# A change to a kernel

A Trainium2 kernel in raw Bass for eight cores. Each change is traced through the code before it is run; then its result is given, and at the end why.

## The inputs

From the reference program:

~~~python
D_MODEL = 1024
BATCH = 8
SEQ = 2048
DEPTH = 1
DEC_BATCH = 32
DEC_SEQ = 32
PAST_LEN = 4096
CHUNK = 64
D_CONV = D_MODEL
D_POOL = D_MODEL
CONV_W = 3
POOL_WINDOWS = (2, 4, 8, 16)
N_POOL_GROUPS = len(POOL_WINDOWS)
POOL_GW = D_POOL // N_POOL_GROUPS
POOL_HIST = max(POOL_WINDOWS) - 1
PLE_DIM = 256
N_IN_COLS = 4 * D_CONV + 2 * D_POOL + 2 * D_MODEL
EPS = 1e-6
kernel_name = "gated_conv_pool_streaming_encoder_step"
def setup_inputs(seed: int = 0) -> dict:
    key = jax.random.key(seed)
    ks = jax.random.split(key, 20)
    f32 = jnp.float32
    nrm = lambda k, shape, scale: jax.random.normal(k, shape, f32) * scale
    return {
        "x_prompt": nrm(ks[0], (BATCH, SEQ, D_MODEL), 1.0),
        "x_sample": nrm(ks[1], (DEC_BATCH, DEC_SEQ, D_MODEL), 1.0),
        "p_prompt": nrm(ks[2], (DEPTH, BATCH, SEQ, PLE_DIM), 1.0),
        "p_sample": nrm(ks[3], (DEPTH, DEC_BATCH, DEC_SEQ, PLE_DIM), 1.0),
        "cache_conv": nrm(ks[4], (DEPTH, DEC_BATCH, CONV_W - 1, D_CONV), 1.0),
        "state_pool": nrm(ks[5], (DEPTH, DEC_BATCH, POOL_HIST, D_POOL), 1.0),
        "g_pre": 1.0 + nrm(ks[6], (DEPTH, D_MODEL), 0.05),
        "w_in": nrm(ks[7], (DEPTH, D_MODEL, N_IN_COLS), D_MODEL ** -0.5),
        "conv_w": nrm(ks[8], (DEPTH, CONV_W, D_CONV), CONV_W ** -0.5),
        "conv_b": nrm(ks[9], (DEPTH, D_CONV), 0.02),
        "w_grp": nrm(ks[10], (DEPTH, N_POOL_GROUPS, POOL_GW, POOL_GW), POOL_GW ** -0.5),
        "pool_scale": 1.0 + nrm(ks[11], (DEPTH, D_POOL), 0.05),
        "w_a_out": nrm(ks[12], (DEPTH, D_CONV, D_MODEL), D_CONV ** -0.5),
        "w_b_out": nrm(ks[13], (DEPTH, D_POOL, D_MODEL), D_POOL ** -0.5),
        "w_o": nrm(ks[14], (DEPTH, D_MODEL, D_MODEL), D_MODEL ** -0.5),
        "g_post": 1.0 + nrm(ks[15], (DEPTH, D_MODEL), 0.05),
        "w_ple": nrm(ks[16], (DEPTH, PLE_DIM, D_MODEL), PLE_DIM ** -0.5),
        "w_pgate": nrm(ks[17], (DEPTH, D_MODEL, D_MODEL), D_MODEL ** -0.5),
    }
~~~

## The kernel

This version passes the check below. Parts that the changes do not touch are left out, as marked.

~~~python
from contextlib import ExitStack
import numpy as np
import concourse.bass as bass
import concourse.mybir as mybir
from concourse.bass_utils import run_bass_kernel_spmd
F32 = mybir.dt.float32
BF16 = mybir.dt.bfloat16
AF = mybir.ActivationFunctionType
ALU = mybir.AluOpType
ENGS = ('pe', 'act', 'dve', 'pool', 'sp')
N_CORES = 8
D = 1024
EPS = 1e-6
WINS = (2, 4, 8, 16)
S_XA, S_BA, S_CA, S_ZA, S_XB, S_ZB, S_GA, S_GB = range(8)
SECS = (S_XA, S_CA, S_BA, S_ZA, S_ZB)
LAT = 0.12
DMA_RATE = 0.30
DMA_LEAD = 1.3
SW_LEAD = 2.3
DMA_START = 2.6
DMA_TAIL = 0.7
MM = 0.2157
def mm_us(n):
    return n / 2400.0 + 0.0025
def act_us(n, ptrs=0):
    return 0.19 + n / 1200.0 + 0.09 * ptrs
def dve_us(n):
    return 0.16 + n / 960.0
def chain_us(n):
    return 0.31 + n / 960.0
def pool_us(n):
    return 0.25 + n * 0.00205
class Region:
    __slots__ = ('name', 'lastw', 'since')
    def __init__(self, name):
        self.name = name
        self.lastw = []
        self.since = []
class Slot:
    __slots__ = ('ap', 'gate', 'owner', 'past', 'name')
    def __init__(self, ap, name, gate=()):
        self.ap = ap
        self.name = name
        self.gate = list(gate)
        self.owner = None
        self.past = []
class Buf:
    __slots__ = ('pools', 'slot', 'left', 'every', 'reg')
    def __init__(self, pools, name):
        self.pools = pools
        self.slot = None
        self.left = 0
        self.every = []
        self.reg = Region(name)
    @property
    def ap(self):
        return self.slot.ap
class Op:
    __slots__ = ('eng', 'emit', 'dur', 'key', 'deps', 'opens', 'bufs', 'dma', 'sem', 'users', 'missing',
                 'ready', 'done', 'at', 'clk', 'know', 'waits', 'tag', 'seq', 'hold', 'out')
class Plan:
    def __init__(self):
        self.all = []
        self.now = 0.0
        self.seqs = {}
        self.filler = None
        self.filler_until = 0.0
    def op(self, eng, emit, dur, key, ins=(), outs=(), opens=(), dma=None, sem=None, after=(), tag='', seq=None, hold=0.0, out=False):
        o = Op()
        o.eng, o.emit, o.dur, o.key, o.dma, o.sem, o.tag = eng, emit, dur, key, dma, sem, tag
        o.opens = list(opens)
        o.users, o.missing, o.ready, o.done, o.at = [], 0, 0.0, None, None
        o.clk, o.know, o.waits = None, None, None
        o.hold = hold
        o.out = out
        o.seq = None
        if seq is not None:
            o.seq = (seq, self.seqs.get(seq, 0))
            self.seqs[seq] = o.seq[1] + 1
        deps = {}
        for x in after:
            deps[id(x)] = x
        bufs = {}
        for x in list(ins) + list(outs) + o.opens:
            if isinstance(x, Buf):
                bufs[id(x)] = x
        for x in ins:
            g = x.reg if isinstance(x, Buf) else x
            assert g.lastw, g.name
            for y in g.lastw:
                deps[id(y)] = y
            g.since.append(o)
        for x in list(outs) + o.opens:
            g = x.reg if isinstance(x, Buf) else x
            for y in g.since + g.lastw:
                if y is not o:
                    deps[id(y)] = y
            g.lastw = [o]
            g.since = []
        deps.pop(id(o), None)
        o.deps = list(deps.values())
        o.bufs = list(bufs.values())
        for b in o.bufs:
            b.left += 1
            b.every.append(o)
        self.all.append(o)
        return o
    def schedule(self):
        for o in self.all:
            for y in o.deps:
                y.users.append(o)
            o.missing = len(o.deps)
        ready = {e: [] for e in ENGS}
        free = {'pe': 1.3, 'act': 1.3, 'dve': 1.1, 'pool': 1.0, 'sp': 0.3}
        order = {e: [] for e in ENGS}
        rings = {'sp': [], 'act': [], 'pool': []}
        events = []
        left = len(self.all)
        now = 0.0
        dma_t = 0.0
        def arrive(o):
            ready[o.eng].append(o)
            ready[o.eng].sort(key=lambda z: z.key)
        for o in self.all:
            if o.missing == 0:
                arrive(o)
        def finish(o, t):
            o.done = t
            for b in o.bufs:
                b.left -= 1
                if b.left == 0:
                    s = b.slot
                    s.owner = None
                    s.past = b.every
            for u in o.users:
                u.missing -= 1
                if u.missing == 0:
                    if u.hold:
                        events.append((now + u.hold, len(events), u, None))
                    else:
                        arrive(u)
        turn = {}
        def place(o):
            if o.seq is not None and o.seq[1] != turn.get(o.seq[0], 0):
                return False
            got = []
            for b in o.opens:
                if b.slot is not None:
                    continue
                pick = None
                for pool in b.pools:
                    for s in pool:
                        if s.owner is None and all(g.done is not None for g in s.gate):
                            if pick is None or (s.past[-1].at if s.past else -1.0) < (pick.past[-1].at if pick.past else -1.0):
                                pick = s
                    if pick is not None:
                        break
                if pick is None:
                    for b2, s in got:
                        s.owner = None
                        b2.slot = None
                    return False
                pick.owner = b
                b.slot = pick
                got.append((b, pick))
            for b, s in got:
                o.deps = o.deps + s.past + s.gate
                if o.dma is not None and o.sem is None:
                    o.sem = s.name
            if o.seq is not None:
                turn[o.seq[0]] = o.seq[1] + 1
            return True
        def ring_step(t):
            nonlocal dma_t
            while True:
                heads = [r for r in rings.values() if r and r[0][0] <= dma_t + 1e-9]
                nxt = [r[0][0] for r in rings.values() if r and r[0][0] > dma_t + 1e-9]
                if not heads:
                    if nxt and min(nxt) <= t:
                        dma_t = min(nxt)
                        continue
                    dma_t = t
                    return
                rate = DMA_RATE / len(heads)
                end = min([dma_t + r[0][1] / rate for r in heads] + nxt + [t])
                for r in heads:
                    r[0][1] -= rate * (end - dma_t)
                dma_t = end
                for r in heads:
                    if r[0][1] <= 1e-6:
                        o = r.pop(0)[2]
                        events.append((end + DMA_TAIL, len(events), o, False))
                if end >= t - 1e-12:
                    return
        def ring_next():
            heads = [r for r in rings.values() if r and r[0][0] <= dma_t + 1e-9]
            nxt = [r[0][0] for r in rings.values() if r and r[0][0] > dma_t + 1e-9]
            if heads:
                rate = DMA_RATE / len(heads)
                return min([dma_t + r[0][1] / rate for r in heads] + nxt)
            return min(nxt) if nxt else None
        while left:
            moved = True
            while moved:
                moved = False
                for e in ENGS:
                    if free[e] > now + 1e-9:
                        continue
                    for i, o in enumerate(ready[e][:40]):
                        if place(o):
                            ready[e].pop(i)
                            o.at = now
                            order[e].append(o)
                            free[e] = now + o.dur
                            if o.dma is None:
                                events.append((now + o.dur + LAT, len(events), o, True))
                            else:
                                rings[e].append([max(now + o.dur + (SW_LEAD if e == 'pool' else DMA_LEAD), DMA_START), o.dma, o])
                            left -= 1
                            moved = True
                            break
                    else:
                        if e == 'pe' and self.filler is not None and now < self.filler_until and self.filler_dep.done is not None:
                            o = self.op('pe', self.filler, 0.45 if now < 9.0 else 0.23, 1e6, after=[self.filler_dep], tag='fill')
                            self.all.pop()
                            o.at = now
                            order[e].append(o)
                            free[e] = now + o.dur
                            self.filler_buf.every.append(o)
                            events.append((now + o.dur + LAT, len(events), o, True))
                            moved = True
            times = [f for f in free.values() if f > now + 1e-9] + [ev[0] for ev in events if ev[0] > now + 1e-9]
            rn = ring_next()
            if rn is not None:
                times.append(max(rn, now + 1e-6))
            if not times:
                if left:
                    stuck = [(e, o.tag, o.key) for e in ENGS for o in ready[e][:6]]
                    raise RuntimeError(f"stuck at {now}: {stuck}")
                break
            now = min(times)
            ring_step(now)
            due = sorted([ev for ev in events if ev[0] <= now + 1e-9], key=lambda z: z[0:2])
            if due:
                events = [ev for ev in events if ev[0] > now + 1e-9]
                for t, _, o, how in due:
                    if how is None:
                        arrive(o)
                    else:
                        finish(o, t)
        self.order = order
        self.span = now
        every = [o for e in ENGS for o in order[e]]
        pos = {id(o): n for e in ENGS for n, o in enumerate(order[e])}
        every.sort(key=lambda o: (o.at, pos[id(o)]))
        cnt = {}
        known = {e: {} for e in ENGS}
        for o in every:
            kn = known[o.eng]
            o.waits = []
            ds = {}
            for y in o.deps:
                if y.eng == 'pe' and o.eng == 'pe':
                    continue
                c, v = y.clk
                if ds.get(c, (0, None))[0] < v:
                    ds[c] = (v, y)
            for v, y in sorted(ds.values(), key=lambda z: -z[1].at):
                c = y.clk[0]
                if kn.get(c, 0) >= v:
                    continue
                o.waits.append((c, v))
                for c2, v2 in y.know.items():
                    if kn.get(c2, 0) < v2:
                        kn[c2] = v2
                kn[c] = v
            if o.dma is None:
                c, inc = o.eng, 1
            else:
                c, inc = o.sem, 16
            cnt[c] = cnt.get(c, 0) + inc
            o.clk = (c, cnt[c])
            o.know = dict(kn)
        self.cnt = cnt
    def out_sems(self):
        last = {}
        for o in self.order['sp']:
            if o.out:
                last[o.sem] = o.at
        return sorted(last, key=last.get)
    def emit_all(self, nc, stack):
        sems = {c: stack.enter_context(nc.semaphore("s_" + c)) for c in self.cnt}
        block = stack.enter_context(nc.Block())
        names = {'pe': 'tensor', 'act': 'scalar', 'dve': 'vector', 'pool': 'gpsimd', 'sp': 'sync'}
        for eng in ENGS:
            def body(e, eng=eng):
                for o in self.order[eng]:
                    for c, v in o.waits:
                        e.wait_ge(sems[c], v)
                    sem = sems[o.clk[0]]
                    inc = 16 if o.dma is not None else 1
                    o.emit(e, lambda ins, sem=sem, inc=inc: ins.then_inc(sem, inc))
                if eng == 'sp':
                    for c in self.out_sems():
                        e.wait_ge(sems[c], self.cnt[c])
            blocks = {'pe': block.tensor, 'act': block.scalar, 'dve': block.vector, 'pool': block.gpsimd, 'sp': block.sync}
            blocks[eng](body)
class Blk:
    pass
def build_program():
    nc = bass.Bass("TRN2", target_bir_lowering=False)
    def din(name, shape):
        return nc.dram_tensor(name, shape, F32, kind="ExternalInput").ap()
    def dout(name, shape):
        return nc.dram_tensor(name, shape, F32, kind="ExternalOutput").ap()
# ... lines 317 to 332 left out
    wfold = nc.dram_tensor("wfold", [8 * 128, D], BF16, kind="Internal").ap()
    P = Plan()
    OP = P.op
    st = ExitStack()
    with st:
        def sb(name, shape, dt):
            return st.enter_context(nc.sbuf_tensor(name, shape, dt))
        def pool(name, n, shape, dt):
            return [Slot(sb(f"{name}{i}", shape, dt), f"{name}{i}") for i in range(n)]
# ... lines 342 to 368 left out
        def f32slots(t, n, name, gate=()):
            v = t[:].bitcast(F32)
            return [Slot(v[:, i * 1024:(i + 1) * 1024], f"{name}{i}", gate) for i in range(n)]
        banks = [Slot(st.enter_context(nc.psum_tensor(f"ps{b}", [128, 512], F32)), f"ps{b}") for b in range(8)]
# ... lines 373 to 389 left out
        R = {}
        def res(name):
            if name not in R:
                R[name] = Region(name)
            return R[name]
        def bank():
            return Buf([banks], "bank")
        idf = Buf([p_s], "idf")
        def f_idf(e, d):
            d(e.memset(idf.ap[:, 0:128], 1.0))
        OP('pool', f_idf, 0.2, -30.9, opens=[idf], tag='idf')
        def f_idf2(e, d):
            d(e.affine_select(out=idf.ap[:, 128:256], in_=idf.ap[:, 0:128], pattern=[[-1, 128]],
                              compare_op=ALU.is_equal, fill=0.0, base=0, channel_multiplier=1))
# ... lines 404 to 408 left out
        def f_c(e, d):
            e.memset(epsc[:], EPS)
            d(e.memset(mhalf[:], -0.5))
# ... lines 412 to 418 left out
        def warm(n):
            def f(e, d):
                ins = None
                for _ in range(n):
                    ins = e.matmul(wb.ap[:, 0:128], lhsT=ident_b[:], rhs=ident_b[:], start=True, stop=True)
                d(ins)
            return f
# ... lines 426 to 451 left out
        def hreg(tl):
            return res(f"h_{tl.gi}")
        def areg(name, j, k):
            return res(f"{name}_{j}_{k.half}_{k.b}")
        T0 = 11.0
        PU = 6 * 8 * MM
        SU = 6 * 8 * mm_us(128)
# ... lines 459 to 466 left out
        def norm(tl, key, key_load, pe_tr, load_after=(), hbs=None, hold=0.0, loaded=None):
# ... lines 468 to 472 left out
            else:
                x = Buf([p_x], f"x{gi}")
                o = OP('sp', lambda e, d: d(e.dma_start(out=x.ap, in_=xd[tl.row:tl.row + 128, :])), 0.42, key_load, opens=[x], dma=0.524,
                       after=load_after, tag=f'ldx{gi}', seq='x' if gi < 8 else None)
            tl.load = o
# ... lines 478 to 492 left out
                def f_tr(e, d):
                    ins = None
                    bv = tb.ap[:].bitcast(BF16)
                    for k in range(8):
                        ins = e.transpose(out=bv[:, k * 128:(k + 1) * 128], in_=hb.ap[:, k * 128:(k + 1) * 128], identity=ident_b[:])
                    d(ins)
# ... lines 499 to 504 left out
            else:
                o = OP('sp', lambda e, d: d(e.dma_start_transpose(out=hv[:, :, tl.rel:tl.rel + 128], in_=hb.ap[:])), 1.7, key + 0.5,
                       ins=[hb], outs=[hreg(tl)], dma=0.45, sem=f"htr{gi % 4}", tag=f'dtr{gi}')
                if hbs is not None:
                    early_tr.append(o)
        def blkw(t, b):
            return t[b * 128:(b + 1) * 128, :].rearrange("p (k c) -> p k c", k=8)
        def load_w(src, key, pools, name, after=(), rd=(), mb=0.524):
            w = Buf(pools, name)
            w_op = OP('pool', lambda e, d: d(e.dma_start(out=w.ap[:], in_=src)), 0.56, key, ins=list(rd), opens=[w], dma=mb, after=after, tag=name, seq='w')
            return w, w_op
        pe_hist = []
        def group(key, bk, N, parts, w, act, ins, opens, tag):
            def f(e, d):
                ins_ = None
                for kk in range(8):
                    ins_ = e.matmul(bk.ap[:, parts[0]:parts[1]], lhsT=w.ap[:, kk, :], rhs=act(kk), start=(kk == 0), stop=(kk == 7))
                d(ins_)
            o = OP('pe', f, 8 * mm_us(N), key, ins=ins, outs=([] if opens else [bk]), opens=([bk] if opens else []), tag=tag)
            pe_hist.append(o)
            return o
        def kview(ap, k):
            if k.samp:
                return ap[:, 0:128].rearrange("p (s c) -> p s c", s=4)
            return ap[:, 0:k.N]
        def tview(t, j, k):
            if k.samp:
                return t[:, j, k.rel:k.rel + 128].rearrange("p (s c) -> p s c", s=4)
            return t[:, j, k.rel:k.rel + k.N]
        def win(ap, k, off, lo, hi):
            if k.samp:
                return ap[:, 0:4 * (off + 32)].rearrange("p (s c) -> p s c", s=4)[:, :, lo:hi]
            return ap[:, lo:hi]
        def p1_groups(j, k, ws, key, tilewise, gs):
            N = k.N
# ... lines 540 to 548 left out
                        gops.append(go)
            else:
                for i, g in enumerate(gs):
                    gops.append(group(key + 8 * mm_us(N) * i, bks[i], N, (0, N), ws[g], lambda kk: hv[:, kk, k.rel:k.rel + N],
                                      [ws[g]] + [hreg(t) for t in k.tiles], True, f'p1_{k.half}_{j}_{k.b}_{g}'))
            return bks, gops
        def p1_conv(j, k, ws, key, tilewise):
            N = k.N
            Es = 32 if k.samp else N
            (b_xa, b_ca, b_ba, b_za), gops = p1_groups(j, k, ws, key, tilewise, (0, 1, 2, 3))
            cw = lambda t: sml[:, j, t:t + 1]
            sm = res("sml")
            g8 = 8 * mm_us(N)
            ke = key + g8
            U = Buf([p_U], "U")
            tu = res(f"tu{j}")
            if k.samp:
                OP('dve', lambda e, d: d(e.tensor_copy(out=win(U.ap, k, 2, 0, 2), in_=hist[:, j, 0:8].rearrange("p (s c) -> p s c", s=4))),
                   0.16, ke, ins=[res("hist")], opens=[U], after=[gops[0]], tag='uin')
            else:
                OP('dve', lambda e, d: d(e.tensor_copy(out=U.ap[:, 0:2], in_=tails[:, j, 0:2])), 0.16, ke, ins=[tu], opens=[U], after=[gops[0]], tag='uin')
            xa = Buf([p_A], "xa")
            OP('act', lambda e, d: d(e.copy(out=kview(xa.ap, k), in_=kview(b_xa.ap, k))), act_us(N), ke + 0.01, ins=[b_xa], opens=[xa], tag='xa')
            OP('dve', lambda e, d: d(e.tensor_tensor(out=win(U.ap, k, 2, 2, 2 + Es), in0=kview(b_ca.ap, k), in1=kview(xa.ap, k), op=ALU.mult)),
               chain_us(N), ke + g8, ins=[b_ca, xa], outs=[U], tag='u')
            if k.samp:
                OP('dve', lambda e, d: d(e.tensor_copy(out=tails[:, j, 2:10].rearrange("p (s c) -> p s c", s=4), in_=win(U.ap, k, 2, 32, 34))),
                   0.2, ke + 6 * g8, ins=[U, res("tsu")], outs=[res(f"tsu{j}")], tag='uout')
            else:
                OP('dve', lambda e, d: d(e.tensor_copy(out=tails[:, j, 0:2], in_=U.ap[:, N:N + 2])), 0.16, ke + g8 + 0.01, ins=[U], outs=[tu], tag='uout')
            c = Buf([p_B], "c")
            cv = lambda: kview(c.ap, k)
            OP('act', lambda e, d: d(e.activation(out=cv(), in_=win(U.ap, k, 2, 2, 2 + Es), func=AF.Identity, bias=cw(3), scale=cw(2))),
               act_us(N, 2), ke + g8 + 0.02, ins=[U, sm], opens=[c], tag='c0')
            OP('dve', lambda e, d: d(e.scalar_tensor_tensor(out=cv(), in0=win(U.ap, k, 2, 1, 1 + Es), scalar=cw(1), in1=cv(), op0=ALU.mult, op1=ALU.add)),
               chain_us(N), ke + g8 + 0.03, ins=[U, sm, c], outs=[c], tag='c1')
            OP('dve', lambda e, d: d(e.scalar_tensor_tensor(out=cv(), in0=win(U.ap, k, 2, 0, Es), scalar=cw(0), in1=cv(), op0=ALU.mult, op1=ALU.add)),
               chain_us(N), ke + g8 + 0.04, ins=[U, sm, c], outs=[c], tag='c2')
            OP('dve', lambda e, d: d(e.tensor_tensor(out=cv(), in0=kview(b_ba.ap, k), in1=cv(), op=ALU.mult)),
               chain_us(N), ke + 2 * g8 + 0.05, ins=[b_ba, c], outs=[c], tag='c3')
            sz = Buf([p_sz], "sz")
            OP('act', lambda e, d: d(e.activation(out=kview(sz.ap, k), in_=kview(b_za.ap, k), func=AF.Silu)), act_us(N), ke + 3 * g8,
               ins=[b_za], opens=[sz], tag='sza')
            OP('dve', lambda e, d: d(e.tensor_tensor(out=tview(vT, j, k), in0=cv(), in1=kview(sz.ap, k), op=ALU.mult)),
               chain_us(N), ke + 3 * g8 + 0.1, ins=[c, sz, r_vreg], outs=[areg("v", j, k)], after=early_tr if j >= 6 and k.half == 0 else (), tag='v')
        def p1_pool(j, k, ws, key):
            N = k.N
            Es = 32 if k.samp else N
            jp = j // 2
            W = WINS[jp]
            (b_xb, b_zb), gops = p1_groups(j, k, ws, key, False, (5, 4))
            g8 = 8 * mm_us(N)
            ke = key + g8
            X = Buf([p_X], "X")
            tx = res(f"tx{j}")
            if k.samp:
                OP('pool', lambda e, d: d(e.tensor_copy(out=win(X.ap, k, 16, 1, 16), in_=hist[:, j, 8:68].rearrange("p (s c) -> p s c", s=4))),
                   0.24, ke - 1.0, ins=[res("histf")], opens=[X], after=[gops[0]], tag='xin')
            else:
                OP('pool', lambda e, d: d(e.tensor_copy(out=X.ap[:, 1:16], in_=ptail[:, j, :])), 0.24, ke - 1.0, ins=[tx], opens=[X], after=[gops[0]], tag='xin')
            E = 16 + Es
            OP('act', lambda e, d: d(e.copy(out=win(X.ap, k, 16, 16, E), in_=kview(b_xb.ap, k))), act_us(N), ke, ins=[b_xb], outs=[X], tag='xb')
            if not k.samp and not (k.half == 1 and k.b == 1):
                OP('pool', lambda e, d: d(e.tensor_copy(out=ptail[:, j, :], in_=X.ap[:, N + 1:N + 16])), 0.24, ke + 0.5, ins=[X], outs=[tx], tag='xout')
            zb = Buf([p_zb], "zb")
            OP('act', lambda e, d: d(e.activation(out=kview(zb.ap, k), in_=kview(b_zb.ap, k), func=AF.Silu)), act_us(N), ke + g8,
               ins=[b_zb], opens=[zb], tag='szb')
            cur, lo, w = X, 1, 1
            while w < W:
                nlo = lo + w
                nxt = Buf([p_s], "s")
                def f(e, d, cur=cur, nxt=nxt, nlo=nlo, w=w):
                    d(e.tensor_tensor(out=win(nxt.ap, k, 16, nlo, E), in0=win(cur.ap, k, 16, nlo, E), in1=win(cur.ap, k, 16, nlo - w, E - w), op=ALU.add))
                OP('pool', f, pool_us(N + 16), ke + 0.1 * w, ins=[cur], opens=[nxt], tag='ps')
                cur, lo, w = nxt, nlo, w * 2
            sw = cur
            first = k.half == 0 and k.b == 0
            if first:
                fx = Buf([p_sg], "fx")
                OP('dve', lambda e, d: d(e.tensor_tensor(out=fx.ap[:, 0:16], in0=sw.ap[:, 16:32], in1=invcnt[:, jp, :], op=ALU.mult)), 0.2,
                   ke + 1.79, ins=[sw, res("invcnt")], opens=[fx], tag='fx')
            OP('dve', lambda e, d: d(e.scalar_tensor_tensor(out=win(sw.ap, k, 16, 16, E), in0=win(sw.ap, k, 16, 16, E), scalar=1.0 / W,
                                                             in1=win(X.ap, k, 16, 16, E), op0=ALU.mult, op1=ALU.subtract)),
               dve_us(N), ke + 1.8, ins=[sw, X], outs=[sw], tag='q')
            if first:
                OP('dve', lambda e, d: d(e.tensor_tensor(out=sw.ap[:, 16:32], in0=fx.ap[:, 0:16], in1=X.ap[:, 16:32], op=ALU.subtract)), 0.2,
                   ke + 1.82, ins=[fx, X, sw], outs=[sw], tag='fx2')
            OP('dve', lambda e, d: d(e.scalar_tensor_tensor(out=tview(qT, j, k), in0=win(sw.ap, k, 16, 16, E), scalar=sml[:, j, 4:5], in1=kview(zb.ap, k),
                                                             op0=ALU.mult, op1=ALU.mult)),
               dve_us(N), ke + 1.9, ins=[sw, zb, res("sml")], outs=[areg("q", j, k)], after=early_tr if j >= 6 and k.half == 0 else (), tag='q2')
        def fold(jp, wt, key, pools):
            ws = []
            for c in range(2):
                w = Buf(pools, f"wf{jp}{c}")
                for hh in range(2):
                    bk = bank()
                    def f(e, d, bk=bk, c=c, hh=hh):
                        ins = None
                        for i in range(4):
                            kk = 4 * hh + i
                            for cb in range(2):
                                ins = e.matmul(bk.ap[:, i * 128:(i + 1) * 128], lhsT=wt[cb].ap[:, kk, :], rhs=wgrp[:, jp, cb, c * 128:(c + 1) * 128],
                                               start=(cb == 0), stop=(cb == 1))
                        d(ins)
                    OP('pe', f, 8 * mm_us(128), key + 0.45 * (2 * c + hh), ins=list(wt) + [res(f"wgrp{jp}")], opens=[bk], tag=f'fold{jp}')
                    OP('act' if hh else 'dve', (lambda e, d, bk=bk, hh=hh, w=w: d(e.copy(out=w.ap[:, 4 * hh:4 * hh + 4, :], in_=bk.ap[:].rearrange("p (k c) -> p k c", k=4)))) if hh else
                       (lambda e, d, bk=bk, hh=hh, w=w: d(e.tensor_copy(out=w.ap[:, 4 * hh:4 * hh + 4, :], in_=bk.ap[:].rearrange("p (k c) -> p k c", k=4)))),
                       act_us(512) if hh else dve_us(512), key + 0.45 * (2 * c + hh) + 0.5, ins=[bk], opens=([w] if hh == 0 else []), outs=([w] if hh else []), tag='foldev')
                j = 2 * jp + c
                OP('sp', lambda e, d, w=w, j=j: d(e.dma_start(out=wfold[j * 128:(j + 1) * 128, :].rearrange("p (k c) -> p k c", k=8), in_=w.ap[:])), 0.42, key + 4.0,
                   ins=[w], outs=[res(f"wfold{j}")], dma=0.26, sem=f"stwf{j % 2}", tag=f'stwf{j}')
                ws.append(w)
            return ws
        def hist_fold(key):
            bk = bank()
            OP('dve', lambda e, d: d(e.tensor_copy(out=hist16[:], in_=hist[:, :, 8:68])), 0.7, key - 1.0, ins=[res("hist")], outs=[res("hist16")], tag='hist16')
            def f(e, d):
                ins = None
                for j in range(8):
                    jp, c = j // 2, j % 2
                    for cb in range(2):
                        ins = e.matmul(bk.ap[:, j * 60:(j + 1) * 60], lhsT=wgrp[:, jp, cb, c * 128:(c + 1) * 128], rhs=hist16[:, 2 * jp + cb, :],
                                       start=(cb == 0), stop=(cb == 1))
                d(ins)
            OP('pe', f, 1.0, key, ins=[res("hist16")] + [res(f"wgrp{g}") for g in range(4)], opens=[bk], tag='histf')
            OP('dve', lambda e, d: d(e.tensor_copy(out=hist[:, :, 8:68], in_=bk.ap[:, 0:480].rearrange("p (j c) -> p j c", j=8))), 0.7, key + 1.0,
               ins=[bk, res("hist16")], outs=[res("histf")], tag='histev')
        def raw_xb(j, w, key):
            bk = bank()
            def f(e, d):
                ins = None
                for kk in range(8):
                    ins = e.matmul(bk.ap[:, 0:75].rearrange("p (s c) -> p s c", s=5), lhsT=w.ap[:, kk, :],
                                   rhs=hT[1][:, kk, 992:1152].rearrange("p (s c) -> p s c", s=5)[:, :, 17:32], start=(kk == 0), stop=(kk == 7))
                d(ins)
            OP('pe', f, 0.42, key, ins=[w] + [hreg(t) for t in H2.tiles[7:]], opens=[bk], tag=f'raw{j}')
            OP('dve', lambda e, d: d(e.tensor_copy(out=tails[:, j, 10:85], in_=bk.ap[:, 0:75])), 0.25, key + 2.0, ins=[bk, res("tsx")], outs=[res(f"tsx{j}")], tag='rawev')
        p2_last = [None]
        def p2_unit(j, k, ws, key, gate_m):
            N = k.N
            hv = hT[k.half]
            g8 = sum(8 * mm_us(kb.N) for kb in halves[k.half].blocks)
            key = key + sum(8 * mm_us(kb.N) for kb in halves[k.half].blocks[:k.b])
            bks = [bank() for _ in range(4)]
            srcs = [(lambda kk: hv[:, kk, k.rel:k.rel + N], [hreg(t) for t in k.tiles])] * 2 + [
                (lambda kk: vT[:, kk, k.rel:k.rel + N], [areg("v", jj, k) for jj in range(8)]),
                (lambda kk: qT[:, kk, k.rel:k.rel + N], [areg("q", jj, k) for jj in range(8)])]
            for g, (act, rr) in enumerate(srcs):
                o = group(key + g8 * g, bks[g], N, (0, N), ws[g], act, [ws[g]] + rr, True, f'p2_{k.half}_{j}_{k.b}_{g}')
                (k.p2h if g < 2 else k.p2v).append(o)
            ke = key + 8 * mm_us(N)
            tt = []
            for g in range(2):
                t = Buf([p_A if g == 0 else p_B], "t")
                tt.append(t)
                OP('act', lambda e, d, t=t, g=g: d(e.activation(out=t.ap[:, 0:N], in_=bks[g].ap[:, 0:N], func=AF.Tanh, scale=0.5)), act_us(N), ke + g8 * g,
                   ins=[bks[g]], opens=[t], tag='tanh')
            for g in range(2):
                OP('dve', lambda e, d, g=g: d(e.scalar_tensor_tensor(out=tt[g].ap[:, 0:N], in0=tt[g].ap[:, 0:N], scalar=1.0, in1=bks[2 + g].ap[:, 0:N],
                                                                    op0=ALU.add, op1=ALU.mult)),
                   chain_us(N), ke + g8 * (2 + g), ins=[tt[g], bks[2 + g]], outs=[tt[g]], tag='gate')
            OP('pool', lambda e, d: d(e.tensor_tensor(out=mT[:, j, k.rel:k.rel + N], in0=tt[0].ap[:, 0:N], in1=tt[1].ap[:, 0:N], op=ALU.add)),
               pool_us(N), ke + g8 * 3 + 0.8, ins=tt, outs=[areg("m", j, k)], after=gate_m, tag='m')
        def p3_tile(tl, key, bigx, big, step, pe_tr, last):
            gi = tl.gi
            k = tl.blk
            pT = Buf([p_pT], "pT")
            OP('pool', lambda e, d: d(e.dma_start(out=pT.ap[:], in_=pd[gi * 128:(gi + 1) * 128, :].rearrange("p (k c) -> p k c", k=2))), 0.56, key - 8.0,
               opens=[pT], dma=0.13, tag=f'ldp{gi}')
            x = Buf(bigx, "xr")
            OP('sp', lambda e, d: d(e.dma_start(out=x.ap, in_=xd[tl.row:tl.row + 128, :])), 0.42, key - 8.0, opens=[x], dma=0.524, tag=f'ldxr{gi}')
            ob = [bank(), bank()]
            hb = Buf([p_hb], "x1b")
            ow = Buf(big, "ow")
            for h in range(2):
                def f(e, d, h=h):
                    ins = None
                    for kk in range(8):
                        ins = e.matmul(ob[h].ap[:], lhsT=mT[:, kk, tl.rel:tl.rel + 128], rhs=wo[:, kk, h * 512:(h + 1) * 512], start=(kk == 0), stop=(kk == 7))
                    d(ins)
                OP('pe', f, 8 * MM, key + 0.1 * h, ins=[res(f"wo{n}") for n in range(8)] + [areg("m", jj, k) for jj in range(8)], opens=[ob[h]], tag=f'o{gi}')
                OP('act', lambda e, d, h=h: d(e.activation(out=hb.ap[:, h * 512:(h + 1) * 512], in_=ob[h].ap[:], func=AF.Square, accum_out=stats[:, gi, 3 + h:4 + h])),
                   act_us(512) + 0.19, key + 1.8 * (h + 1), ins=[ob[h], res("stats0")], opens=([hb] if h == 0 else []), outs=([] if h == 0 else [hb]) + [res(f"ss{h}_{gi}")], tag='sq2')
                OP('act', lambda e, d, h=h: d(e.activation(out=stats[:, gi, 5 + h:6 + h], in_=stats[:, gi, 3 + h:4 + h], func=AF.Identity,
                                                        bias=(epsc[:, 0:1] if h == 0 else stats[:, gi, 5:6]), scale=0.25 / D)),
                   0.29, key + 1.8 * (h + 1) + 0.05, ins=[res(f"ss{h}_{gi}"), res("consts")] + ([] if h == 0 else [res(f"ms0_{gi}")]), outs=[res(f"ms{h}_{gi}")], tag='ms2')
            OP('pool', lambda e, d: d(e.tensor_tensor(out=stats[:, gi, 7:8], in0=stats[:, gi, 6:7], in1=mhalf[:, 0:1], op=ALU.pow)), 0.57, key + 3.8,
               ins=[res(f"ms1_{gi}"), res("consts")], outs=[res(f"rs2_{gi}")], tag='pow2')
            owh = [Region(f"ow{h}") for h in range(2)]
            for h in range(2):
                sl = slice(h * 512, (h + 1) * 512)
                OP('dve', lambda e, d, h=h, sl=sl: d(e.scalar_tensor_tensor(out=ow.ap[:, sl], in0=ob[h].ap[:], scalar=stats[:, gi, 7:8], in1=gbc[:, sl],
                                                                          op0=ALU.mult, op1=ALU.mult)),
                   chain_us(512), key + 4.0 + 0.1 * h, ins=[ob[h], res(f"rs2_{gi}"), res("gpost")] + ([ow] if h else []), outs=[owh[h]], opens=([ow] if h == 0 else []), tag='r')
            x1_ops = []
            for h in range(2):
                sl = slice(h * 512, (h + 1) * 512)
                OP('dve', lambda e, d, sl=sl: d(e.tensor_tensor(out=ow.ap[:, sl], in0=ow.ap[:, sl], in1=x.ap[:, sl], op=ALU.add)),
                   dve_us(512), key + 4.2 + 0.1 * h, ins=[x, ow], outs=[owh[h]], tag='x1')
                x1_ops.append(OP('act', lambda e, d, sl=sl: d(e.copy(out=hb.ap[:, sl], in_=ow.ap[:, sl])), act_us(512), key + 4.4 + 0.1 * h,
                                 ins=[owh[h], ow], outs=[hb], tag='x1b'))
            x1T = Buf([p_x1T], "x1T")
            if pe_tr:
                tb = bank()
                def f_tr(e, d):
                    ins = None
                    bv = tb.ap[:].bitcast(BF16)
                    for kk in range(8):
                        ins = e.transpose(out=bv[:, kk * 128:(kk + 1) * 128], in_=hb.ap[:, kk * 128:(kk + 1) * 128], identity=ident_b[:])
                    d(ins)
                OP('pe', f_tr, 0.6, key - 4.0, ins=[hb, res("ident")], opens=[tb], tag='x1tr')
                OP('dve', lambda e, d: d(e.tensor_copy(out=x1T.ap[:], in_=tb.ap[:].bitcast(BF16).rearrange("p (k c) -> p k c", k=8))), 0.7, key - 4.0,
                   ins=[tb], opens=[x1T], tag='x1ev')
            else:
                OP('sp', lambda e, d: d(e.dma_start_transpose(out=x1T.ap[:], in_=hb.ap[:])), 1.7, key + 5.0, ins=[hb], opens=[x1T], dma=0.45, tag=f'dtx{gi}')
            pieces = ((0, 256), (256, 512), (512, 768), (768, 896), (896, 1024)) if last else ((0, 512), (512, 1024))
            for h, (c0, c1) in enumerate(pieces):
                sl = slice(c0, c1)
                n = c1 - c0
                bg, be = bank(), bank()
                def f_g(e, d, bg=bg, sl=sl, n=n):
                    ins = None
                    for kk in range(8):
                        ins = e.matmul(bg.ap[:, 0:n], lhsT=x1T.ap[:, kk, :], rhs=wpg[:, kk, sl], start=(kk == 0), stop=(kk == 7))
                    d(ins)
                def f_e(e, d, be=be, sl=sl, n=n):
                    ins = None
                    for kk in range(2):
                        ins = e.matmul(be.ap[:, 0:n], lhsT=pT.ap[:, kk, :], rhs=wple[:, kk, sl], start=(kk == 0), stop=(kk == 1))
                    d(ins)
# ... lines 779 to 793 left out
                if last:
                    OP('sp', lambda e, d, sl=sl: d(e.dma_start(out=yd[tl.row:tl.row + 128, sl], in_=ow.ap[:, sl])), 0.42, ke + 1.0,
                       ins=[ow, yr], dma=0.00052 * n, sem=f"st{h}_{gi}", out=True, tag=f'sty{gi}')
            if not last:
                OP('sp', lambda e, d: d(e.dma_start(out=yd[tl.row:tl.row + 128, :], in_=ow.ap)), 0.42, key + step + 5.0, ins=[ow, owh[0], owh[1]], dma=0.524,
                   sem=f"st_{gi % 4}", out=True, tag=f'sty{gi}')
        x0 = Buf([p_x], "x0")
        x0_load = OP('sp', lambda e, d: d(e.dma_start(out=x0.ap, in_=xd[0:128, :])), 0.42, -39.5, opens=[x0], dma=0.524, tag='ldx0', seq='x')
        OP('sp', lambda e, d: d(e.dma_start(out=grow[0:1, :], in_=g_pre[0:1, :])), 0.4, -39.0, outs=[r_vreg], dma=0.02, sem="ld_g", tag='ldg', seq='x')
        gb = [bank(), bank()]
        for h in range(2):
# ... lines 805 to 810 left out
        def f_t0(e, d):
            e.memset(ptail[:], 0.0)
            d(e.memset(tails[:], 0.0))
        OP('pool', f_t0, 0.85, -18.0, after=[H1.tiles[1].pow], outs=[res(f"tu{j}") for j in range(8)] + [res(f"tx{j}") for j in range(8)] + [res("tsu"), res("tsx")], tag='tails0')
        def f_inv(e, d):
            ins = None
            for g, W in enumerate(WINS):
                ins = e.memset(invcnt[:, g, W - 1:16], 1.0 / W)
                for t in range(W - 1):
                    ins = e.memset(invcnt[:, g, t:t + 1], 1.0 / (t + 1))
            d(ins)
        OP('pool', f_inv, 1.1, 8.0, after=[H1.tiles[2].pow], outs=[res("invcnt")], tag='invcnt')
        OP('sp', lambda e, d: d(e.dma_start(out=sml[:], in_=sm5.rearrange("p (j c) -> p j c", j=8))), 0.4, -33.0, outs=[res("sml")], dma=0.3, sem="ld_sml", tag='ldsml', seq='x')
        OP('dve', lambda e, d: d(e.tensor_copy(out=stats[:, 16, 1:2], in_=wb.ap[:, 0:1])), 0.2, -10.5, ins=[wb, H1.tiles[3].done_r], outs=[res("warm_out")], tag='warm_out')
        wins = {}
        w_ops = {}
        def load_secs(half, j, key, pools, secs, after=()):
            ws = wins.setdefault((half, 1, j), [None] * 6)
            for g in secs:
                ws[g], w_ops[(half, j, g)] = load_w(blkw(w_in, SECS[g] * 8 + j), key + 1.5 * g, pools, f'w{half}{j}{g}', after)
        def load_wt(jp, key, pools):
            wt = []
            for cb in range(2):
                w, o = load_w(w_xbt[(2 * jp + cb) * 128:(2 * jp + cb + 1) * 128, :].rearrange("p (k c) -> p k c", k=8), key + 0.1 * cb, pools, f't{jp}{cb}')
                wt.append(w)
            o = OP('pool', lambda e, d: d(e.dma_start(out=wgrp[:, jp, :, :], in_=w_grp[jp * 256:(jp + 1) * 256, :].rearrange("(k p) c -> p k c", k=2))), 0.6,
                   key + 0.3, outs=[res(f"wgrp{jp}")], dma=0.26, sem=f"ld_wgrp{jp}", tag='ldwgrp', seq='w')
            return wt
        def load_p2(half, j, key, pools):
            ws = []
            for g, src in enumerate((blkw(w_in, S_GA * 8 + j), blkw(w_in, S_GB * 8 + j), blkw(w_a_out, j), blkw(w_b_out, j))):
                w, o = load_w(src, key + 1.5 * g, pools, f'v{half}{j}{g}')
                ws.append(w)
            wins[(half, 2, j)] = ws
            return o
        FU = 4 * 8 * mm_us(128)
        G8 = 8 * MM
        def h2_norms(j, kj):
            for n in {2: (), 3: (0, 1), 4: (2, 3), 5: (4, 5), 6: (6, 7), 7: (8,)}[j]:
                norm(H2.tiles[n], kj + 5.0 + 8.0 * (n % 2), kj - 10.0 + 8.0 * (n % 2), False, load_after=[w_ops[(0, j, 4)]], hold=4.0)
# ... lines 851 to 867 left out
        for jp in range(1, 4):
# ... lines 869 to 875 left out
            for j in (2 * jp, 2 * jp + 1):
                kj = kp + FU + (j % 2) * 2 * PU
                wins[(0, 1, j)][5] = wf[j % 2]
                if j == 4:
                    OP('sp', lambda e, d: d(e.dma_start(out=hist[:], in_=smh.rearrange("p (j c) -> p j c", j=8))), 0.4, 60.0, outs=[res("hist")], dma=0.3,
                       sem="ld_hist", tag='ldhist', after=[w_ops[(0, 3, 4)]])
                for k in H1.blocks:
                    p1_conv(j, k, wins[(0, 1, j)], kj + k.b * PU, False)
# ... lines 884 to 896 left out
        for j in range(8):
            kj = T_P2[0] + j * 2 * 4 * 8 * MM
            w_last = load_p2(0, j, kj - 30.0, [p_w])
            for name, dst, src, kk in rl[2 * j:2 * j + 2]:
                OP('pool', lambda e, d, dst=dst, src=src, kk=kk: d(e.dma_start(out=dst[:, kk, :], in_=src[kk * 128:(kk + 1) * 128, :])), 0.57, kj - 5.0,
                   outs=[res(f"{name}{kk}")], dma=0.524, sem=f"ld_{name}{kk}", after=norm_done + (p2_done[-1:] if j > 1 else []), tag=f'{name}{kk}')
            if j == 1:
                OP('pool', lambda e, d: d(e.dma_start(out=wple[:], in_=w_ple.rearrange("(k p) c -> p k c", k=2))), 0.8, kj, outs=[res("wple")], dma=1.05, sem="ld_wple", after=[w_last], tag='ldwple')
                OP('dve', lambda e, d: d(e.tensor_scalar(out=wple[:], in0=wple[:], scalar1=0.5, scalar2=None, op0=ALU.mult)), 0.7, kj + 10.0,
                   ins=[res("wple")], outs=[res("wple")], tag='wple2')
            if j == 2:
                OP('sp', lambda e, d: d(e.dma_start(out=gbc[:], in_=g_post[0:1, :].partition_broadcast(128))), 0.42, kj, outs=[res("gbc0"), res("gbc1"), res("gpost")], dma=0.5,
                   sem="ld_gpost", after=norm_done, tag='ldgpost')
                OP('dve', lambda e, d: d(e.tensor_scalar(out=gbc[:], in0=gbc[:], scalar1=0.5, scalar2=None, op0=ALU.mult)), 0.7, kj + 10.0,
                   ins=[res("gpost")], outs=[res("gpost")], tag='gpost2')
# ... lines 912 to 919 left out
        for j in range(8):
            kj = T_P1[1] + j * per_j
            load_secs(1, j, kj - 25.0, [p_wh, p_w], (0, 1, 2, 3, 4))
            w, o = load_w(wfold[j * 128:(j + 1) * 128, :].rearrange("p (k c) -> p k c", k=8), kj - 20.0, [p_wh, p_w], f'wx{j}', rd=[res(f"wfold{j}")], mb=0.26)
            wins[(1, 1, j)][5] = w
            w_raw, o = load_w(blkw(w_in, S_XB * 8 + j), kj - 19.0, [p_wh, p_w], f'wr{j}')
# ... lines 926 to 931 left out
        for j in range(8):
# ... lines 933 to 936 left out
            if j == 1:
                OP('sp', lambda e, d: d(e.dma_start(out=std, in_=tails[:].rearrange("p j c -> p (j c)"))), 0.42, kj + 5.0,
                   ins=[res(f"tu{n}") for n in range(8)] + [res(f"tsu{n}") for n in range(8)] + [res(f"tsx{n}") for n in range(8)],
                   dma=0.35, sem="st_tails", out=True, tag='sttails')
        gateV = [o for k in H2.blocks for o in k.p2v]
        p_big2 = f32slots(vT_, 4, "bv", gate=gateV) + f32slots(qT_, 4, "bq", gate=gateV)
        for n, tl in enumerate(H2.tiles):
            p3_tile(tl, T_P3 + n * 7.8, [p_big[:1], p_big2[:4]], [p_big[1:], p_big2[4:]], 12.0, n >= len(H2.tiles) - 1, n == len(H2.tiles) - 1)
        P.schedule()
        P.emit_all(nc, st)
    return nc, P
_NC_CACHE = {}
# ... lines 949 to 982 left out
~~~

## The check

Each version is built for the chip and then run in the instruction-level simulator with its race detector on. The run must end, and the outputs must be finite and agree with the reference within bounds. A version can fail by a data race, a semaphore race, a deadlock, NaN or inf, wrong values, a read of memory that it has not written, or a refusal by the build. The simulator fills memory that was never written with NaN and refuses most reads of bytes that still belong to an earlier tile.

## Change 1, to the kernel above

~~~diff
--- before.py
+++ after.py
@@ -15,12 +15,14 @@
 S_XA, S_BA, S_CA, S_ZA, S_XB, S_ZB, S_GA, S_GB = range(8)
 SECS = (S_XA, S_CA, S_BA, S_ZA, S_ZB)
 LAT = 0.12
-DMA_RATE = 0.30
+DMA_RATE = ((0.0, 0.36), (4.4, 0.20), (7.0, 0.33), (46.0, 0.30))
 DMA_LEAD = 1.3
 SW_LEAD = 2.3
 DMA_START = 2.6
 DMA_TAIL = 0.7
 MM = 0.2157
+def dma_rate(t):
+    return [r for t0, r in DMA_RATE if t0 <= t + 1e-9][-1]
 def mm_us(n):
     return n / 2400.0 + 0.0025
 def act_us(n, ptrs=0):
@@ -182,8 +184,8 @@
                         continue
                     dma_t = t
                     return
-                rate = DMA_RATE / len(heads)
-                end = min([dma_t + r[0][1] / rate for r in heads] + nxt + [t])
+                rate = dma_rate(dma_t) / len(heads)
+                end = min([dma_t + r[0][1] / rate for r in heads] + nxt + [t] + [t0 for t0, _ in DMA_RATE if t0 > dma_t + 1e-9])
                 for r in heads:
                     r[0][1] -= rate * (end - dma_t)
                 dma_t = end
@@ -197,8 +199,8 @@
             heads = [r for r in rings.values() if r and r[0][0] <= dma_t + 1e-9]
             nxt = [r[0][0] for r in rings.values() if r and r[0][0] > dma_t + 1e-9]
             if heads:
-                rate = DMA_RATE / len(heads)
-                return min([dma_t + r[0][1] / rate for r in heads] + nxt)
+                rate = dma_rate(dma_t) / len(heads)
+                return min([dma_t + r[0][1] / rate for r in heads] + nxt + [t0 for t0, _ in DMA_RATE if t0 > dma_t + 1e-9])
             return min(nxt) if nxt else None
         while left:
             moved = True
~~~

### Trace

1. The hunks, in order.
- Hunk 1: `DMA_RATE` becomes four (start, rate) pairs, and `dma_rate(t)` is added.
- Hunk 2: `ring_step` takes `dma_rate(dma_t)` and also cuts `end` at the next breakpoint.
- Hunk 3: `ring_next` gets the same two edits.
- No instruction, shape or operand changes. The modelled DMA finish times feed `o.at`, `order[e]`, the slot picks, `o.sem = s.name`, the wait values and the number of filler matmuls.

2. Does `dma_rate` always return a value? `dma_t` starts at 0.0 and the first pair starts at 0.0, so the list is never empty. It gives 0.36 at t=2.6, 0.20 at 4.4, 0.33 at 7.0 and 0.30 from 46.0 on. The printed uses of `DMA_RATE` as a number were the two replaced lines.

3. Does `ring_step` end?
- `x0_load` is issued at 0.3. It starts at max(0.3+0.42+1.3, 2.6) = 2.6 and, alone, ends at 2.6+0.524/0.36 = 4.056.
- At a breakpoint, `end` = 4.4 and `dma_t` = 4.4. The filter `t0 > dma_t + 1e-9` drops 4.4, so the next cut is 7.0.
- After 46.0 the added list is empty and `min` still has the heads.
- `times.append(max(rn, now + 1e-6))` keeps `now` rising. The build loop advances.

4. Can the new order deadlock? An op with dependencies becomes ready only when `u.missing` reaches 0 in `finish`. A slot is picked only when `s.owner is None` and every gate has `done`. So every dependency has an earlier `at`, and each engine's stream follows `at`. All waits point backwards in one total order, which rules out a cycle. `y.clk` is also set before use, since `every.sort` goes by `at`.

5. Can the planner get stuck? The loop that calls `place` searches only `ready[e][:40]`, and slot holders could block each other under a different timing. The pool sizes lie in left-out lines, so this cannot be counted.

6. Are slot reuses ordered on any schedule? `o.deps = o.deps + s.past + s.gate`, with `s.past = b.every`, makes the opener wait on every user of the previous buffer, except that a `pe` opener follows `pe` users by queue order alone. Fillers join through `self.filler_buf.every.append(o)`. The `warm_out` read waits on `H1.tiles[3].done_r`. Whether `filler_until` ends before that read and before the release of `wb` depends on left-out lines.

7. Semaphores named after slots. A DMA that opens slot s increments `s.name`. The next DMA on that semaphore opens the same slot and waits on `s.past`, which contains the first DMA, or the users of a later buffer whose opener waited for it. Only one DMA is in flight per semaphore, whichever slot is picked.

8. Shared named semaphores. The Trainium skill, DMA: Bandwidth & Descriptors, warns that two DMAs in flight on one semaphore let a wait of 16 pass early. It also states that completion is not FIFO per issuing engine.
- `stwf{j % 2}`: j=0 and j=2 share `stwf0`, with counts 16, 32, 48, 64. No printed dependency links `stwf0` for j=0 to j=2. The reader `wx{j}` on pool waits for 16·(j//2+1), and it comes in the `seq='w'` chain long after all folds.
- For j=0, the wait of 16 is sound only if sp already knew the first store was finished when it issued j=2. That knowledge comes through `o.know`, for example via a slot reuse of `wf00`, whose `past` holds the store. Such a reuse depends on the schedule.
- `htr{gi % 4}`: the transposes gi and gi+4 share a semaphore. `hb` comes from a pool whose `past` holds the earlier transpose, so the chain closes when the slot cycles back within four tiles. The pool size is left out.
- `st_{gi % 4}` is waited on at its full `self.cnt[c]` at the end, and partially through `ow` slot reuse. These stores are in the late phase.

9. How far does the schedule move? The rate rises from 0.30 to 0.33 between 7 and 46, dips to 0.20 between 4.4 and 7.0, and is unchanged after 46. `FU` + 2·2·`PU` ≈ 1.8 + 41.4 separates the keys of successive folds from `fold(1)` on. Between two stores on one `stwf` semaphore lie many weight loads through slots, and `fold(jp)` takes its slots from pools in left-out lines. A 10% change moves times by a few microseconds, far less than that gap. Slot picks favour the oldest `past[-1].at`, so the rotation stays roughly cyclic.

10. Are there undeclared dependencies that timing alone hid? `hist16` reads `hist` after `ldhist` through `res("hist")`. `histev` writes `hist[:, :, 8:68]` with `hist16` in `ins`, and `uin` reads only `0:8`. `uout` for samples writes `tails[:, j, 2:10]` after `tsu`, and `sttails` lists every `tu`, `tsu` and `tsx`. These printed accesses are ordered by regions.

11. Weighing. The change only alters the planner's clock. Data waits are rebuilt from `o.deps` for whatever order results, and `e.wait_ge(sems[c], v)` emits them. No printed line gives a fault that is certain. The riskiest items are the partial waits on `htr{gi % 4}` and `stwf{j % 2}`, which would be a semaphore race if a changed slot pick breaks the knowledge chain. The line that guards them is `o.deps = o.deps + s.past + s.gate`. A stuck planner ranks second. The forecast is a pass.

Verdict before the run: it passes the check (chance of passing: 80 in 100).

### Result

The version failed with a semaphore race.

~~~text
SemaphoreRace: SP (I-8643) increments semaphore 132:s_stwf1 from 16 to 32 and is not ordered after Pool (I-7803)'s wait for it >= 16, which can be met by SP (I-8635) (incremented it to 16) and also by this update: on hardware the wait may pass after either.
~~~

## Trying a fix

Step 8 names this fault. Here `s_stwf1` going 16 to 32 is the store for j=3, `SP (I-8643)`; j=1 is `SP (I-8635)`. Change 1's rates moved the schedule. The repair must order each store after its predecessor; a shared region does so without more semaphores, likewise for `htr` and `st_`.

~~~diff
--- before.py
+++ after.py
@@ -507,5 +507,5 @@
             else:
                 o = OP('sp', lambda e, d: d(e.dma_start_transpose(out=hv[:, :, tl.rel:tl.rel + 128], in_=hb.ap[:])), 1.7, key + 0.5,
-                       ins=[hb], outs=[hreg(tl)], dma=0.45, sem=f"htr{gi % 4}", tag=f'dtr{gi}')
+                       ins=[hb], outs=[hreg(tl), res(f"sem_htr{gi % 4}")], dma=0.45, sem=f"htr{gi % 4}", tag=f'dtr{gi}')
                 if hbs is not None:
                     early_tr.append(o)
@@ -659,5 +659,5 @@
                 j = 2 * jp + c
                 OP('sp', lambda e, d, w=w, j=j: d(e.dma_start(out=wfold[j * 128:(j + 1) * 128, :].rearrange("p (k c) -> p k c", k=8), in_=w.ap[:])), 0.42, key + 4.0,
-                   ins=[w], outs=[res(f"wfold{j}")], dma=0.26, sem=f"stwf{j % 2}", tag=f'stwf{j}')
+                   ins=[w], outs=[res(f"wfold{j}"), res(f"sem_stwf{j % 2}")], dma=0.26, sem=f"stwf{j % 2}", tag=f'stwf{j}')
                 ws.append(w)
             return ws
@@ -799,5 +799,5 @@
             if not last:
                 OP('sp', lambda e, d: d(e.dma_start(out=yd[tl.row:tl.row + 128, :], in_=ow.ap)), 0.42, key + step + 5.0, ins=[ow, owh[0], owh[1]], dma=0.524,
-                   sem=f"st_{gi % 4}", out=True, tag=f'sty{gi}')
+                   outs=[res(f"sem_st{gi % 4}")], sem=f"st_{gi % 4}", out=True, tag=f'sty{gi}')
         x0 = Buf([p_x], "x0")
         x0_load = OP('sp', lambda e, d: d(e.dma_start(out=x0.ap, in_=xd[0:128, :])), 0.42, -39.5, opens=[x0], dma=0.524, tag='ldx0', seq='x')
~~~

Each DMA on these shared semaphores now depends on the one before it, so SP holds its full count before issuing the next. The later increment then follows every increment that a partial wait counted. No semaphore or memory is added. The new edges point backwards in creation order, so a stuck planner would need later DMAs on a semaphore to hold every slot that an earlier one still needs, such as the `hb` or `ow` slots. A race on a semaphore named in a left-out line is the other risk. Chance of passing: 88 in 100.

The patched version passed the check.

The run confirms that the reported race is gone; the patched version was not run on a chip. The `sem_stwf` hunk cures the fault: a later store's increment now follows the earlier one's landing. It gives up overlap between stores on one semaphore. The claim that the repair must order each store after its predecessor was too strict: an edge that puts the later store after Pool's wait, or a semaphore for each store, would also remove this race. The `sem_htr` and `sem_st` hunks close the same slip, but no run tested them alone, so neither is proven needed. That the second increment is j=3 is likely, read from the count.

## Why change 1 failed

An increment that a partial wait did not count is safe when ordered after the wait, or after the increments that it counted. Before the patch neither order was declared. Before the change, slot picks likely supplied one.

The message does not say which Pool instruction holds the wait. It may be the `wx{j}` load, or a `load_w` that opens a folded weight's slot, since `s.past` holds its store. The pools that `fold` draws from are in left-out lines, so the second is likely but not shown.

The Trainium skill, DMA: Bandwidth & Descriptors, warns of early passing when two DMAs overlap; the message does not show both in flight.

The trace in hindsight. Step 8 found the semaphore family and named one order that makes the wait safe, that "sp already knew the first store was finished when it issued j=2". As a general rule its "only if" is too strict, since a store issued after the wait is safe too. It then left the answer to the schedule. It also weighed only the wait at `wx{j}`, and not the earlier one that `s.past` would create if `load_w` reused a folded weight's slot.

Step 9 closed on distance, "far less than that gap", and on a "roughly cyclic" rotation. A time gap orders nothing. It also weighed only "a 10% change", leaving out the rate of 0.36 before 4.4 and making light of the dip to 0.20, which is a third.

Step 11 named `o.deps = o.deps + s.past + s.gate` as the guard. That line orders an opener after old users and so can create a partial wait. It orders the next store on the semaphore only if the slot picks happen to pass the knowledge on to SP.

The passing run of the patched version does not show whether `htr{gi % 4}` was ever at fault.

To carry over. When a change moves only a planner's timing, list each DMA semaphore shared by name (`j % 2`) and every partial wait on it, slot-reuse waits included. Ask which declared edge puts the next increment after that wait or after the increments that it counted, because an order that comes from slot picks or time gaps can vanish.
